# A change to a kernel

A Trainium2 kernel in Tile. Each change is traced through the code before it is run; then its result is given, and at the end why.

## The inputs

From the reference program:

~~~python
D_MODEL = 1024
BATCH = 1
SEQ = 512
DEPTH = 2
N_MIXERS = 2
N_HGRN_LAYERS = (DEPTH + 1) // 2
N_ATTN_LAYERS = DEPTH // 2
HGRN_EXPAND = 128
HGRN_HEADS = D_MODEL // HGRN_EXPAND
HGRN_KEY_DIM = HGRN_EXPAND
HGRN_VAL_DIM = D_MODEL // HGRN_HEADS
HGRN_QK_WIDTH = HGRN_HEADS * HGRN_KEY_DIM
HGRN_V_WIDTH = HGRN_HEADS * HGRN_VAL_DIM
HGRN_IN_WIDTH = 2 * HGRN_QK_WIDTH + 2 * HGRN_V_WIDTH
HGRN_CHUNK = 64
ATTN_HEAD_DIM = 128
DILATED_GROUPS = ((128, 1), (512, 4), (2048, 16))
HEADS_PER_GROUP = 4
N_GROUPS = len(DILATED_GROUPS)
ATTN_HEADS = HEADS_PER_GROUP * N_GROUPS
ATTN_WIDTH = ATTN_HEADS * ATTN_HEAD_DIM
ROPE_THETA = 10000.0
D_FF = ((8 * D_MODEL // 3 + 255) // 256) * 256
NORM_EPS = 1e-6
DEPTH_2 = 1
D_RNN = D_MODEL
RG_HEADS = 4
RG_BLOCK = D_RNN // RG_HEADS
RG_C = 8.0
CONV4_WIDTH = 4
D_CONV = D_MODEL
CONV3_WIDTH = 3
D_FF_2 = ((8 * D_MODEL + 3 * 256 - 1) // (3 * 256)) * 256
PLE_DIM = 256
EPS = 1e-6
W_IN = sum(IN_SPLITS)
_drawn_inputs = setup_inputs
def setup_inputs(seed=0):
    out = dict(first_inputs(seed))
    for name, value in second_inputs(seed + 1).items():
        if name != "x":
            out[name + "_2"] = value
    return out
def setup_inputs(seed=0):
    import zlib
    import numpy as np
    out = dict(_drawn_inputs(seed))
    spreads = {}
    factors = {'hgrn_out_norm': 3.08,
     'b_rg_r_2': 61.482,
     'b_rg_i_2': 32.893,
     'g_ple_2': 7.301,
     'norm_ffn': 3.586,
     'attn_w_qkv': 3.229,
     'attn_w_out': 3.226}
    for name, (base, spread) in spreads.items():
        noise = np.random.default_rng([zlib.crc32(name.encode()), seed]).standard_normal(out[name].shape)
        drawn = base * np.exp(spread * noise) if base else spread * noise
        out[name] = __import__('jax').numpy.asarray(drawn.astype(out[name].dtype))
    for name, factor in factors.items():
        out[name] = (out[name] * factor).astype(out[name].dtype)
    return out
~~~

## The kernel

This version passes the check below.

~~~python
from contextlib import ExitStack
import concourse.bass as bass
import concourse.tile as tile
from concourse import mybir
from concourse._compat import with_exitstack
F32 = mybir.dt.float32
F32R = mybir.dt.float32r
U8 = mybir.dt.uint8
AF = mybir.ActivationFunctionType
ALU = mybir.AluOpType
AX = mybir.AxisListType
P = 128
T = 512
NB = T // P
D = 1024
KD = D // P
DFF = 2816
KF = DFF // P
EPS = 1e-6
NEG = -1e30
HEADS = 8
DILS = (1, 4, 16)
ASCALE = 128 ** -0.5
_VEC = {}
_nv = 0
for _name, _n in (
    ("norm_mix", 16), ("norm_ffn", 16), ("lb", 24), ("final_norm", 8), ("g_mix", 8),
    ("conv4_w", 32), ("conv4_b", 8), ("b_r", 8), ("b_i", 8), ("lam", 8), ("conv3_w", 24),
    ("g_ffn", 8), ("g_ple", 8), ("g_final", 8), ("out_norm", 1),
):
    _VEC[_name] = (_nv, _n)
    _nv += _n
NVEC = _nv
def weave(*gens):
    live = [[g, 0, n] for g, n in gens]
    while live:
        e = min(live, key=lambda e: (e[1] + 0.5) / e[2])
        if next(e[0], live) is live:
            live.remove(e)
        e[1] += 1
def run(gen, steps=None):
    if steps is None:
        for _ in gen:
            pass
    else:
        for _ in range(steps):
            next(gen, None)
def chain(*gens):
    for g in gens:
        yield from g
@with_exitstack
def model(ctx: ExitStack, tc: tile.TileContext, a: dict, out: bass.AP):
    nc = tc.nc
    const = ctx.enter_context(tc.tile_pool(name="const", bufs=1))
    wp = ctx.enter_context(tc.tile_pool(name="wp", bufs=1))
    act = ctx.enter_context(tc.tile_pool(name="act", bufs=1))
    sm = ctx.enter_context(tc.tile_pool(name="sm", bufs=1))
    psp = ctx.enter_context(tc.tile_pool(name="psp", bufs=8, space=bass.MemoryType.PSUM))
    V, S, G, PE = nc.vector, nc.scalar, nc.gpsimd, nc.tensor
    def t2k(dt=F32, name="t"):
        return act.tile([P, T], dt, tag="t", name=name, bufs=57)
    def small(n, tag, bufs=2):
        return sm.tile([P, n], F32, tag=tag, name=tag, bufs=bufs)
    def psum(name="ps"):
        return psp.tile([P, T], F32, tag="ps", name=name)
    def f(x):
        return x.bitcast(F32)
    vec = const.tile([P, NVEC], F32, name="vec")
    nc.sync.dma_start(vec, a["vec"])
    h = [t2k(name="h") for _ in range(KD)]
    raw0 = [wp.tile([P, KD * P], F32, tag="raw", name="raw", bufs=3) for _ in range(2)]
    for k in range(KD):
        if k % 4 == 0:
            for i in range(2):
                c = slice(k * P, (k + 4) * P)
                nc.sync.dma_start(raw0[i][:, c], a["hgrn_fq"][0, :, i * KD * P + k * P:i * KD * P + (k + 4) * P])
                if i == 0 and k == 0:
                    nc.sync.dma_start(h[0], a["xT"][0])
        if k:
            nc.sync.dma_start(h[k], a["xT"][k])
    pin = tc.keep_in_program_order
    def par(name, i=0, n=1):
        o = _VEC[name][0] + i
        return vec[:, o:o + n]
    ident = const.tile([P, P], F32, name="ident")
    nc.sync.dma_start(ident, a["ident"])
    masks = const.tile([P, 7, 64], F32, name="masks")
    nc.sync.dma_start(masks, a["hmask"])
    ones = const.tile([P, P], F32, name="ones")
    G.memset(ones, 1.0)
    nhalf = const.tile([P, NB], F32, name="nhalf")
    G.memset(nhalf, -0.5)
    def weights(src, n, shape):
        size = shape[0] * shape[1]
        raw = wp.tile([P, n * size], F32, tag="raw", name="raw", bufs=3)
        if len(src.shape) == 3:
            nc.sync.dma_start(raw.rearrange("p (n x) -> p n x", n=n), src.rearrange("n p x -> p n x"))
        else:
            nc.sync.dma_start(raw, src)
        got = []
        for i in range(n):
            x = raw[:, i * size:(i + 1) * size]
            hi = wp.tile([P, size], F32R, tag="hi", name="whi", bufs=4)
            S.copy(hi, x)
            lo = wp.tile([P, size], F32R, tag="lo", name="wlo", bufs=4)
            V.tensor_sub(lo, x, f(hi))
            got.append([t.rearrange("p (k m) -> p k m", k=shape[0]) for t in (hi, lo)])
        return got
    def mm3(ps, wh, wl, xh, xl, start, stop):
        PE.matmul(ps, wh, xh, start=start, stop=False)
        PE.matmul(ps, wh, xl, start=False, stop=False)
        PE.matmul(ps, wl, xh, start=False, stop=stop)
    def group(items, xs, *cuts):
        n = len(xs)
        at = (0, *cuts, n)
        for lo, hi in zip(at[:-1], at[1:]):
            for ps, w in items:
                for k in range(lo, hi):
                    per = n // (len(w) // 2)
                    wh, wl = w[2 * (k // per):2 * (k // per) + 2]
                    mm3(ps, wh[:, k % per], wl[:, k % per], xs[k][0], xs[k][1], k == 0, k == n - 1)
                    yield
    def split(src, name="u"):
        hi = t2k(F32R, name + "h")
        S.copy(hi, src)
        lo = t2k(F32R, name + "l")
        V.tensor_sub(lo, src, f(hi))
        return hi, lo
    def split_scaled(src, scale, name="u", pin=lambda x: x):
        hi = t2k(F32R, name + "h")
        pin(S.activation(hi, src, AF.Copy, scale=scale))
        lo = t2k(F32R, name + "l")
        pin(V.scalar_tensor_tensor(lo, src, scale, f(hi), op0=ALU.mult, op1=ALU.subtract))
        return hi, lo
    def rstd_of(ss, n, tag, width):
        ms = small(width, tag + "m")
        V.tensor_scalar(ms, ss, 1.0 / n, EPS, op0=ALU.mult, op1=ALU.add)
        r = small(width, tag + "r")
        G.tensor_tensor(r, ms, nhalf[:, :width], op=ALU.pow)
        return r
    class Norm:
        def __init__(self, gains=None):
            self.gains, self.u, self.acc, self.pre, self.acc2 = gains, [], None, None, None
        def feed(self, k, x):
            self.part(k, x)
            self.square(x, k)
        def part(self, k, x):
            if self.gains is not None:
                self.u.append(split_scaled(x, self.gains[:, k:k + 1]))
        def add_square(self, acc, x, scale=1.0):
            sq = t2k(name="sq")
            S.activation(sq, x, AF.Square, scale=scale)
            if acc is None:
                return sq
            n = t2k(name="acc")
            V.tensor_add(n, acc, sq)
            return n
        def square(self, x, k):
            self.acc = self.add_square(self.acc, x)
            if self.pre is not None:
                self.acc2 = self.add_square(self.acc2, x, self.pre[:, k:k + 1])
        def total(self, acc):
            ps = psum("psn")
            for b in range(NB):
                PE.matmul(ps[:, b:b + 1], acc[:, b * P:(b + 1) * P], ones[:, 0:1], start=True, stop=True)
            return ps[:, 0:NB]
        def diag(self, r):
            dg = t2k(name="dg")
            for b in range(NB):
                V.tensor_scalar(dg[:, b * P:(b + 1) * P], ident, r[:, b:b + 1], None, op0=ALU.mult)
            return dg
        def mean(self):
            self.r = rstd_of(self.total(self.acc), D, "rms", NB)
            if self.pre is not None:
                v = small(NB, "rms_v")
                V.tensor_mul(v, self.total(self.acc2), self.r)
                v2 = small(NB, "rms_v2")
                V.tensor_mul(v2, v, self.r)
                r2 = rstd_of(v2, D, "rms2", NB)
                rr = small(NB, "rms_rr")
                V.tensor_mul(rr, self.r, r2)
                self.dg1, self.r = self.r, rr
            self.dg = self.diag(self.r)
        def spread(self, keep=True):
            ps = psum("psR")
            PE.matmul(ps, ones, self.dg, start=True, stop=True)
            if keep:
                self.R = t2k(name="R")
                S.copy(self.R, ps)
            else:
                self.R = ps
    def with_norm(gen, norm, wait=20, more=7):
        run(gen, wait)
        norm.mean()
        run(gen, more)
        norm.spread()
        run(gen)
    def add_to(hs, k, ps, nxt=None):
        n = t2k(name="h")
        V.tensor_add(n, hs[k], ps)
        hs[k] = n
        if nxt:
            nxt.feed(k, n)
    def scaled(ps, by, name):
        t = t2k(name=name)
        V.tensor_mul(t, ps, by)
        return t
    def hgrn(nxt):
        nm = Norm(par("norm_mix", 0, 8))
        w = [[wp.tile([P, KD * P], F32R, tag=t, name="w" + t, bufs=4) for t in ("hi", "lo")] for _ in range(2)]
        def part(i, k):
            c = slice(k * P, (k + 4) * P)
            pin(S.copy(w[i][0][:, c], raw0[i][:, c]))
            pin(V.tensor_sub(w[i][1][:, c], raw0[i][:, c], f(w[i][0][:, c])))
        for k in range(KD):
            if k % 4 == 0:
                part(0, k)
            nm.u.append(split_scaled(h[k], par("norm_mix", k), pin=pin))
            if k % 4 == 0:
                part(1, k)
        u = nm.u
        w = [[t.rearrange("p (k m) -> p k m", k=KD) for t in x] for x in w]
        ps2 = psum("psf"), psum("psq")
        run(group(list(zip(ps2, w)), u, *range(1, KD)))
        for k in range(KD):
            nm.square(h[k], k)
        lg = [par("lb", 8 * i, 8) for i in range(3)]
        mx = small(8, "lbm", 1)
        pin(V.tensor_max(mx, lg[0], lg[1]))
        mx2 = small(8, "lbm2", 1)
        V.tensor_max(mx2, mx, lg[2])
        e = small(24, "lbe", 1)
        for i in range(3):
            V.tensor_sub(e[:, 8 * i:8 * i + 8], lg[i], mx2)
        e2 = small(24, "lbe2", 1)
        S.activation(e2, e, AF.Exp)
        den = small(8, "lbd", 1)
        V.tensor_add(den, e2[:, 0:8], e2[:, 8:16])
        den2 = small(8, "lbd2", 1)
        V.tensor_add(den2, den, e2[:, 16:24])
        rec = small(8, "lbr", 1)
        V.reciprocal(rec, den2)
        lb = small(8, "lb", 1)
        V.tensor_mul(lb, e2[:, 0:8], rec)
        c2 = small(8, "c2", 1)
        V.tensor_scalar(c2, lb, -0.5, 0.5, op0=ALU.mult, op1=ALU.add)
        c1 = small(8, "c1", 1)
        V.tensor_add(c1, lb, c2)
        nc2 = small(8, "nc2", 1)
        V.tensor_scalar(nc2, c2, -1.0, None, op0=ALU.mult)
        mask4 = const.tile([P, 7, 256], U8, name="mask4")
        vals, gates, yTs = {}, {}, {}
        ys = [None] * HEADS
        def values(c):
            pss = [psum(f"psv{b}") for b in range(NB)]
            for kh in range(2):
                w = weights(a["hgrn_i"][c, kh], 2, (2, T))
                for k in range(4 * kh, 4 * kh + 4):
                    hi, lo = w[k // 2 % 2]
                    for b in range(NB):
                        uh, ul = (x[:, b * P:(b + 1) * P] for x in u[k])
                        PE.matmul(pss[b], uh, hi[:, k % 2, :], start=k == 0, stop=False)
                        PE.matmul(pss[b], uh, lo[:, k % 2, :], start=False, stop=False)
                        PE.matmul(pss[b], ul, hi[:, k % 2, :], start=False, stop=k == KD - 1)
                        yield
            for b in range(NB):
                v = t2k(name="v")
                S.activation(v, pss[b], AF.Copy, scale=nm.r[:, b:b + 1])
                vals[c, b] = v
        def right(x, m):
            return x.rearrange("p (n two m) -> p n two m", two=2, m=m)[:, :, 1, :]
        def left(x, m):
            return x.rearrange("p (n two m) -> p n two m", two=2, m=m)[:, :, 0, :]
        def front(hd, psf, psq):
            f1 = scaled(psf, nm.R, "f1")
            th = t2k(name="th")
            S.activation(th, f1, AF.Tanh, scale=0.5)
            fg = t2k(name="fg")
            V.tensor_scalar(fg, th, c2[:, hd:hd + 1], c1[:, hd:hd + 1], op0=ALU.mult, op1=ALU.add)
            kB = t2k(name="kB")
            V.tensor_scalar(kB, th, nc2[:, hd:hd + 1], c2[:, hd:hd + 1], op0=ALU.mult, op1=ALU.add)
            q1 = scaled(psq, nm.R, "q1")
            q = t2k(name="q")
            S.activation(q, q1, AF.Silu)
            return q, kB, fg
        heads = {}
        def head_qf(hd, done=True):
            w = weights(a["hgrn_fq"][hd], 2, (KD, P))
            psf = psum("psf")
            yield from group([(psf, w[0])], u)
            psq = psum("psq")
            yield from group([(psq, w[1])], u)
            heads[hd] = front(hd, psf, psq) if done else (psf, psq)
        def grow(A, kB, tot, m):
            n = T // (2 * m)
            tv = tot.rearrange("p (n two) -> p n two", two=2)
            V.tensor_mul(right(A, m), right(A, m), tv[:, :, 0:1].to_broadcast([P, n, m]))
            V.tensor_mul(left(kB, m), left(kB, m), tv[:, :, 1:2].to_broadcast([P, n, m]))
        def head_scores(hd):
            q, kB, fg = heads.pop(hd)
            ps = psum("psd")
            for b in range(NB):
                c = slice(b * P, (b + 1) * P)
                PE.matmul(ps[:, c], kB[:, c], q[:, c], start=True, stop=True)
            sc = t2k(name="sc")
            V.tensor_mul(sc.rearrange("p (b t) -> p b t", b=NB), ps.rearrange("p (b t) -> p b t", b=NB),
                         ident.unsqueeze(1).to_broadcast([P, NB, P]))
            A = t2k(name="A")
            V.tensor_mul(A, q, fg)
            yield
            tot = fg
            m = 1
            for lv in range(7):
                ps = psum("psl")
                for b in range(NB):
                    c = slice(b * P, (b + 1) * P)
                    PE.matmul(ps[:, b * 64:(b + 1) * 64].rearrange("p (n m) -> p n m", m=m), kB[:, c],
                              right(A[:, c], m), start=True, stop=True)
                grow(A, kB, tot, m)
                nt = sm.tile([P, T // (2 * m)], F32, tag=f"tot{lv}", name=f"tot{lv}", bufs=2)
                V.tensor_mul(nt, tot[:, 0::2], tot[:, 1::2])
                tot = nt
                V.copy_predicated(right(sc, m), mask4[:, lv].rearrange("p (n m) -> p n m", m=m),
                                  ps[:, 0:256].rearrange("p (n m) -> p n m", m=m))
                m *= 2
                yield
            psa = psum("psa")
            for i, (s, t) in enumerate(((0, 1), (2, 3))):
                PE.matmul(psa[:, i * P:(i + 1) * P], kB[:, s * P:(s + 1) * P], A[:, t * P:(t + 1) * P],
                          start=True, stop=True)
            grow(A, kB, tot, m)
            sa = act.tile([P, 2 * P], F32, tag="sa", name="sa", bufs=2)
            S.copy(sa, psa[:, 0:2 * P])
            yield
            psb = psum("psb")
            for s in range(2):
                PE.matmul(psb[:, s * 256:(s + 1) * 256], kB[:, s * P:(s + 1) * P], A[:, 256:512],
                          start=True, stop=True)
            sb = t2k(name="sb")
            S.copy(sb, psb)
            heads[hd] = sc, sa, sb
            yield
        def head_out(hd):
            sc, sa, sb = heads.pop(hd)
            c, o = divmod(hd, 4)
            vv = [vals[c, b][:, o * P:(o + 1) * P] for b in range(NB)]
            ps = psum("pso")
            def parts(t):
                got = [(sc[:, t * P:(t + 1) * P], t)]
                if t in (1, 3):
                    got.append((sa[:, (t // 2) * P:(t // 2 + 1) * P], t - 1))
                if t >= 2:
                    for s in range(2):
                        got.append((sb[:, s * 256 + (t - 2) * P:s * 256 + (t - 1) * P], s))
                return got
            ss = small(NB, "oss")
            sq = t2k(name="osq")
            for t in range(NB):
                got = parts(t)
                for i, (w, s) in enumerate(got):
                    PE.matmul(ps[:, t * P:(t + 1) * P], w, vv[s], start=i == 0, stop=i == len(got) - 1)
                yield
            for t in range(NB):
                S.activation(sq[:, t * P:(t + 1) * P], ps[:, t * P:(t + 1) * P], AF.Square, accum_out=ss[:, t:t + 1])
            rs = rstd_of(ss, P, "on", NB)
            y = t2k(name="y")
            V.tensor_mul(y.rearrange("p (b v) -> p b v", b=NB), ps.rearrange("p (b v) -> p b v", b=NB),
                         rs.unsqueeze(2).to_broadcast([P, NB, P]))
            yield
            yield
            pt = psum("pst")
            for b in range(NB):
                PE.transpose(pt[:, b * P:(b + 1) * P], y[:, b * P:(b + 1) * P], ident)
            yT = t2k(name="yT")
            S.activation(yT, pt, AF.Copy, scale=par("out_norm"))
            yTs[hd] = yT
            merge(hd)
            yield
        def gate(hd):
            w = weights(a["hgrn_g"][hd], 1, (KD, P))
            ps = psum("psg")
            yield from group([(ps, w[0])], u)
            g1 = scaled(ps, nm.R, "g1")
            gs = t2k(name="gs")
            S.activation(gs, g1, AF.Silu)
            gates[hd] = gs
            merge(hd)
        def merge(hd):
            if hd in yTs and hd in gates:
                z = t2k(name="z")
                V.tensor_mul(z, yTs.pop(hd), gates.pop(hd))
                ys[hd] = split(z, "y")
        with_norm(head_qf(1, False), nm, 6, 6)
        heads[0] = front(0, *ps2)
        heads[1] = front(1, *heads[1])
        pin(V.tensor_copy(mask4.rearrange("p l (b x) -> p l b x", b=NB), masks.unsqueeze(2).to_broadcast([P, 7, NB, 64])))
        weave((head_scores(0), 11), (head_scores(1), 11),
              (chain(values(0), head_qf(2), head_qf(3), values(1)), 96))
        weave((head_scores(2), 11), (head_scores(3), 11), (chain(head_out(0), head_out(1)), 14),
              (chain(head_qf(4), head_qf(5), gate(0), gate(1)), 48))
        weave((head_scores(4), 11), (head_scores(5), 11), (chain(head_out(2), head_out(3)), 14),
              (chain(head_qf(6), head_qf(7), gate(2), gate(3)), 48))
        weave((head_scores(6), 11), (head_scores(7), 11), (chain(head_out(4), head_out(5)), 14),
              (chain(*[gate(i) for i in range(4, 8)]), 32))
        last = chain(head_out(6), head_out(7))
        items = []
        for mp in range(2):
            w = weights(a["hgrn_out"][mp], 2, (KD, P))
            items += [(psum("psm"), w[i]) for i in range(2)]
        class Ys:
            def __len__(self):
                return KD
            def __getitem__(self, k):
                return ys[k]
        weave((group(items, Ys(), KD - 2), 32), (last, 19))
        for m in range(4):
            add_to(h, m, items[m][0], nxt)
        for mp in range(2, 4):
            w = weights(a["hgrn_out"][mp], 2, (KD, P))
            for i in range(2):
                ps = psum("psm")
                run(group([(ps, w[i])], ys))
                add_to(h, 2 * mp + i, ps, nxt)
    def ffn(hs, nm, w_in, w_down, nxt, between=None):
        u = nm.u
        hid = []
        def hidden(psg, psu):
            g1 = scaled(psg, nm.R, "g1")
            gs = t2k(name="gs")
            S.activation(gs, g1, AF.Silu)
            u1 = scaled(psu, nm.R, "u1")
            z = t2k(name="hid")
            V.tensor_mul(z, u1, gs)
            hid.append(z)
        items = []
        for j in range(2):
            w = weights(a[w_in][j], 2, (KD, P))
            items += [(psum("psgu"), w[i]) for i in range(2)]
        with_norm(group(items, u, 4), nm)
        for j in range(2):
            hidden(items[2 * j][0], items[2 * j + 1][0])
        first = {}
        for j in range(2, KF):
            w = weights(a[w_in][j], 2, (KD, P))
            psg, psu = psum("psg"), psum("psu")
            run(group([(psg, w[0])], u))
            run(group([(psu, w[1])], u))
            if j == KF - 1:
                for k in range(2):
                    first[k] = split(hid[k], "hd")
            hidden(psg, psu)
        due = []
        for mh in range(2):
            pss = [psum(f"psd{i}") for i in range(4)]
            w = {}
            for k in range(KF):
                if k % 4 == 0:
                    n = min(2, (KF - k) // 2)
                    got = weights(a[w_down][mh, k // 2:k // 2 + n], n, (2, T))
                    for i in range(n):
                        w[k // 2 + i] = got[i]
                hi, lo = w[k // 2]
                xh, xl = first.pop(k, None) or split(hid[k], "hd")
                for m in range(4):
                    c = slice(m * P, (m + 1) * P)
                    mm3(pss[m], hi[:, k % 2, c], lo[:, k % 2, c], xh, xl, k == 0, k == KF - 1)
                if due and k % 3 == 2:
                    add_to(hs, *due.pop(0), nxt)
            due += [(4 * mh + m, pss[m]) for m in range(4)]
            if mh == 0:
                for k in range(2):
                    first[k] = split(hid[k], "hd")
                if between:
                    between()
        for m, ps in due:
            add_to(hs, m, ps)
        for m, _ in due:
            nxt.part(m, hs[m])
        for m, _ in due:
            nxt.square(hs[m], m)
    def attention(nm, nxt):
        ropes = const.tile([P, 2, T], F32, name="ropes")
        pin(nc.sync.dma_start(ropes, a["rope"]))
        amask = const.tile([P, 3, P], F32, name="amask")
        pin(nc.sync.dma_start(amask, a["amask"]))
        maskr = const.tile([P, 3, P], F32R, name="maskr")
        pin(S.copy(maskr, amask))
        identr = const.tile([P, P], F32R, name="identr")
        pin(S.copy(identr, ident))
        u = nm.u
        def order(x, dil):
            return x.rearrange("p (j r) -> p r j", r=dil)
        def roped(ps, dil, name):
            t1 = t2k(name="t1")
            V.tensor_mul(t1, ps, cs[0])
            t2 = t2k(name="t2")
            V.tensor_mul(t2[0:64], ps[64:128], cs[1][64:128])
            V.tensor_mul(t2[64:128], ps[0:64], cs[1][0:64])
            o = t2k(name=name)
            V.tensor_add(o.rearrange("p (r j) -> p r j", r=dil), order(t1, dil), order(t2, dil))
            return o
        cs, qk, pr, st = [], {}, {}, {}
        def pair(j):
            w = weights(a["attn_qk"][j], 2, (KD, P))
            return [(psum("psqk"), w[i]) for i in range(2)]
        def rope_pair(j, items):
            qk[j] = roped(items[0][0], DILS[j // 4], "Q"), roped(items[1][0], DILS[j // 4], "K")
        def pairs(g):
            for j in range(4 * g, 4 * g + 4):
                items = pair(j)
                yield from group(items, u)
                rope_pair(j, items)
        def by_head(x):
            return x.rearrange("p (h s) -> p h s", h=4)
        def scores(g):
            for b in range(NB):
                st[g, b] = sm.tile([P, 2, 4], F32, tag=f"st{g}{b}", name=f"st{g}{b}")
                units = [(b, 0 if g < 2 else 2)] + ([(b - 1, 1)] if g == 0 and b else [])
                pss = []
                for s, mk in units:
                    ps = psum("pss")
                    PE.matmul(by_head(ps), identr, maskr[:, mk].unsqueeze(1).to_broadcast([P, 4, P]),
                              start=True, stop=False)
                    for i in range(4):
                        q, k = qk[4 * g + i]
                        PE.matmul(ps[:, i * P:(i + 1) * P], q[:, b * P:(b + 1) * P], k[:, s * P:(s + 1) * P],
                                  start=False, stop=i == 3)
                    pss.append(ps)
                    yield
                m, l = st[g, b][:, 0, :], st[g, b][:, 1, :]
                V.reduce_max(m, by_head(pss[0]), axis=AX.X)
                if len(units) > 1:
                    m2 = small(4, "mx2")
                    V.reduce_max(m2, by_head(pss[1]), axis=AX.X)
                    V.tensor_max(m, m, m2)
                nb = small(4, "nb")
                V.tensor_scalar(nb, m, -ASCALE, None, op0=ALU.mult)
                ls = [l] + [small(4, "l2") for _ in units[1:]]
                for (s, _), ps, ll in zip(units, pss, ls):
                    p = t2k(name="prob")
                    for i in range(4):
                        S.activation(p[:, i * P:(i + 1) * P], ps[:, i * P:(i + 1) * P], AF.Exp, scale=ASCALE,
                                     bias=nb[:, i:i + 1], accum_out=ll[:, i:i + 1])
                    pr.setdefault((g, b), []).append((s, p))
                if len(units) > 1:
                    V.tensor_add(l, l, ls[1])
        ctok = {}
        def stats():
            nat = {}
            for w in range(2):
                for g, dil in enumerate(DILS):
                    ps = psum("psst")
                    for b in range(NB):
                        PE.transpose(ps[0:4, b * P:(b + 1) * P], st[g, b][:, w, :], ident)
                    nat[w, g] = t2k(name="nat")[0:4]
                    S.copy(nat[w, g].rearrange("p (j r) -> p j r", r=dil), ps[0:4].rearrange("p (r j) -> p j r", r=dil))
                    yield
            top = t2k(name="top")[0:4]
            V.tensor_max(top, nat[0, 0], nat[0, 1])
            V.tensor_max(top, top, nat[0, 2])
            den = t2k(name="den")[0:4]
            for g in range(3):
                V.tensor_sub(nat[0, g], nat[0, g], top)
                S.activation(nat[0, g], nat[0, g], AF.Exp, scale=ASCALE)
                V.tensor_mul(nat[1, g], nat[1, g], nat[0, g])
            V.tensor_add(den, nat[1, 0], nat[1, 1])
            V.tensor_add(den, den, nat[1, 2])
            for _ in range(12):
                yield
            ps = psum("psc")
            for w in range(2):
                for g, dil in enumerate(DILS):
                    x = nat[0, g] if w == 0 else den
                    if dil > NB:
                        y = t2k(name="nato")[0:4]
                        S.copy(y.rearrange("p (r j) -> p r j", r=dil), order(x, dil))
                        x, dil = y, 1
                    x = order(x, dil)
                    for b in range(NB):
                        c = 4 * (12 * w + NB * g + b)
                        xx = x[:, b, :] if dil == NB else x[:, 0, b * P:(b + 1) * P]
                        PE.transpose(ps[:, c:c + 4], xx, ident[0:4, 0:4])
                    yield
            rec = small(48, "rec", 1)
            V.reciprocal(rec, ps[:, 48:96])
            ct = small(48, "ctok", 1)
            V.tensor_mul(ct, ps[:, 0:48], rec)
            ctok[0] = ct
        vt = {}
        def values():
            for hp in range(6):
                w = weights(a["attn_v"][hp], 2, (KD, P))
                for i in range(2):
                    hd = 2 * hp + i
                    dil = DILS[hd // 4]
                    ps = psum("psv")
                    yield from group([(ps, w[i])], u)
                    vf = t2k(name="vf")
                    V.tensor_mul(vf.rearrange("p (r j) -> p r j", r=dil), order(ps, dil), order(nm.R, dil))
                    late.append((hd, vf))
                    if len(late) > 1:
                        turn()
            turn()
        late = []
        def turn():
            hd, vf = late.pop(0)
            pt = psum("psvt")
            for b in range(NB):
                PE.transpose(pt[:, b * P:(b + 1) * P], vf[:, b * P:(b + 1) * P], ident)
            v = t2k(name="vt")
            S.copy(v, pt)
            vt[hd] = v
        os = [None] * 12
        def outs(g):
            dil = DILS[g]
            pts = {}
            for b in range(NB):
                for s, p in pr.pop((g, b)):
                    x = t2k(name="pn")
                    c = ctok[0][:, (g * NB + b) * 4:(g * NB + b) * 4 + 4]
                    V.tensor_mul(by_head(x), by_head(p), c.unsqueeze(2).to_broadcast([P, 4, P]))
                    pt = psum("pspt")
                    for i in range(4):
                        PE.transpose(pt[:, i * P:(i + 1) * P], x[:, i * P:(i + 1) * P], ident)
                    y = t2k(name="pT")
                    S.copy(y, pt)
                    pts.setdefault(b, []).append((s, y))
                    yield
            for i in range(4):
                ps = psum("pso")
                v = vt.pop(4 * g + i)
                for b in range(NB):
                    for n, (s, y) in enumerate(pts[b]):
                        PE.matmul(ps[:, b * P:(b + 1) * P], v[:, s * P:(s + 1) * P],
                                  y[:, i * P:(i + 1) * P], start=n == 0, stop=n == len(pts[b]) - 1)
                src = ps.rearrange("p (r j) -> p j r", r=dil)
                oh = t2k(F32R, "oh")
                S.copy(oh.rearrange("p (j r) -> p j r", r=dil), src)
                ol = t2k(F32R, "ol")
                V.tensor_sub(ol.rearrange("p (j r) -> p j r", r=dil), src, f(oh).rearrange("p (j r) -> p j r", r=dil))
                os[4 * g + i] = oh, ol
                yield
        items = pair(0) + pair(1)
        with_norm(group(items, u, 4), nm)
        for i in range(2):
            cs.append(t2k(name="cs"))
            V.tensor_mul(cs[i], ropes[:, i, :], nm.R)
        for j in range(2):
            rope_pair(j, items[2 * j:2 * j + 2])
        for j in range(2, 4):
            items = pair(j)
            run(group(items, u))
            rope_pair(j, items)
        weave((pairs(1), 64), (scores(0), 7))
        weave((pairs(2), 64), (scores(1), 4))
        vg = values()
        sg = chain(scores(2), stats(), outs(0), outs(1))
        run(vg, 3)
        weave((vg, 93), (sg, 4 + 24 + 11 + 8))
        class Os:
            def __len__(self):
                return 12
            def __getitem__(self, k):
                return os[k]
        items = []
        for m in range(2):
            w = weights(a["attn_out"][m], 2, (6, P))
            items.append((psum("psm"), w[0] + w[1]))
        weave((group(items, Os(), 8), 24), (outs(2), 10))
        for m in range(2):
            add_to(h, m, items[m][0], nxt)
        for m in range(2, KD):
            w = weights(a["attn_out"][m], 2, (6, P))
            ps = psum("psm")
            run(group([(ps, w[0] + w[1])], os))
            add_to(h, m, ps, nxt)
    def hybrid_norm():
        gg = small(8, "gg", 1)
        V.tensor_mul(gg, par("final_norm", 0, 8), par("g_mix", 0, 8))
        n = Norm(gg)
        n.pre = par("final_norm", 0, 8)
        return n
    def hybrid(n1, nxt):
        lam = par("lam", 0, 8)
        ab = small(8, "sp_a", 1)
        pin(V.tensor_scalar(ab, lam, -1.0, None, op0=ALU.mult))
        V.tensor_tensor(ab, ab, lam, op=ALU.min)
        z = small(8, "sp_z", 1)
        pin(S.activation(z, ab, AF.Exp))
        d = small(8, "sp_d", 1)
        V.tensor_scalar(d, z, 2.0, None, op0=ALU.add)
        V.reciprocal(d, d)
        w = small(8, "sp_w", 1)
        V.tensor_mul(w, z, d)
        w2 = small(8, "sp_w2", 1)
        V.tensor_mul(w2, w, w)
        s = small(8, "sp_s", 1)
        G.memset(s, 2.0 / 17)
        for n in (15, 13, 11, 9, 7, 5, 3, 1):
            V.tensor_mul(s, s, w2)
            V.tensor_scalar(s, s, 2.0 / n, None, op0=ALU.add)
        V.tensor_mul(s, s, w)
        neg = small(8, "sp_n", 1)
        V.tensor_scalar(neg, lam, -1.0, 0.0, op0=ALU.mult, op1=ALU.max)
        sp2 = small(8, "sp2", 1)
        V.tensor_add(sp2, s, neg)
        V.tensor_scalar(sp2, sp2, 2.0, None, op0=ALU.mult)
        sp4 = small(8, "sp4", 1)
        V.tensor_scalar(sp4, sp2, -2.0, None, op0=ALU.mult)
        hb = small(16, "hb", 1)
        V.tensor_scalar(hb[:, 0:8], par("b_r", 0, 8), 0.5, None, op0=ALU.mult)
        V.tensor_scalar(hb[:, 8:16], par("b_i", 0, 8), 0.5, None, op0=ALU.mult)
        u = n1.u
        fac = {}
        def stream(name, c):
            w = weights(a["w2_" + name][c], 2, (KD, P))
            return [(psum("ps_" + name), w[i]) for i in range(2)]
        def go(name, c):
            items = stream(name, c)
            run(group(items, u))
            return [ps for ps, _ in items]
        xc, us, hs = {}, {}, {}
        def padded(name):
            xp = act.tile([P, T + 4], F32, tag="xp", name=name, bufs=2)
            G.memset(xp[:, 0:4], 0.0)
            return xp
        def rnn_in(c, pss):
            for i in range(2):
                j = 2 * c + i
                xp = padded("xp")
                V.tensor_mul(xp[:, 4:T + 4], pss[i], fac["R"])
                y = t2k(name="xc")
                V.tensor_scalar(y, xp[:, 4:T + 4], par("conv4_w", 24 + j), par("conv4_b", j),
                                op0=ALU.mult, op1=ALU.add)
                for k in range(3):
                    V.scalar_tensor_tensor(y, xp[:, 1 + k:T + 1 + k], par("conv4_w", 8 * k + j), y,
                                           op0=ALU.mult, op1=ALU.add)
                xc[j] = y
                us[j] = split(y, "xc")
        def gates(c):
            w = weights(a["w2_rg"][c], 2, (2, 2 * P))
            tg = []
            for which in range(2):
                hi, lo = w[which]
                for i in range(2):
                    ps = psum("ps_rg")
                    for k in range(2):
                        cc = slice(i * P, (i + 1) * P)
                        mm3(ps, hi[:, k, cc], lo[:, k, cc], us[2 * c + k][0], us[2 * c + k][1], k == 0, k == 1)
                    t = t2k(name="tg")
                    j = 2 * c + i
                    S.activation(t, ps, AF.Tanh, scale=0.5, bias=hb[:, 8 * which + j:8 * which + j + 1])
                    tg.append(t)
            tps, das = [], []
            for i in range(2):
                j = 2 * c + i
                tp = t2k(name="tp")
                S.activation(tp, tg[i], AF.Tanh, scale=sp2[:, j:j + 1], bias=sp2[:, j:j + 1])
                tps.append(tp)
                da = t2k(name="da")
                S.activation(da, tg[i], AF.Exp, scale=sp4[:, j:j + 1], bias=sp4[:, j:j + 1])
                das.append(da)
            for i in range(2):
                S.activation(tps[i], tps[i], AF.Sqrt, scale=0.25)
            for i in range(2):
                j = 2 * c + i
                gx = t2k(name="gx")
                V.scalar_tensor_tensor(gx, tg[2 + i], 1.0, xc.pop(j), op0=ALU.add, op1=ALU.mult)
                V.scalar_tensor_tensor(tps[i], das[i], 1.0, tps[i], op0=ALU.add, op1=ALU.mult)
                V.tensor_mul(gx, gx, tps[i])
                hs[j] = t2k(name="hs")
                V.tensor_tensor_scan(hs[j], das[i], gx, 0.0, op0=ALU.mult, op1=ALU.add)
                us.pop(j)
        def conv_in(pc, px, c):
            got = []
            for i in range(2):
                j = 2 * c + i
                c1 = scaled(pc[i], fac["RS"], "c1")
                xp = padded("cx")
                V.tensor_mul(xp[:, 4:T + 4], px[i], c1)
                y = t2k(name="cv")
                V.tensor_scalar(y, xp[:, 4:T + 4], par("conv3_w", 16 + j), None, op0=ALU.mult)
                for k in range(2):
                    V.scalar_tensor_tensor(y, xp[:, 2 + k:T + 2 + k], par("conv3_w", 8 * k + j), y,
                                           op0=ALU.mult, op1=ALU.add)
                V.tensor_mul(y, y, fac["R"])
                got.append(y)
            return got
        ms = [None] * 8
        rx0, cc0 = stream("rnn_x", 0), stream("conv_c", 0)
        g = chain(group(rx0 + cc0, u, 4))
        run(g, 20)
        n1.mean()
        run(g, 9)
        n1.spread()
        run(g)
        fac["R"] = n1.R
        fac["RS"] = t2k(name="RS")
        V.tensor_mul(fac["RS"], fac["R"], fac["R"])
        rx1, cx0 = stream("rnn_x", 1), stream("conv_x", 0)
        run(group(rx1 + cx0, u))
        rnn_in(0, [ps for ps, _ in rx0])
        pc = [ps for ps, _ in cc0]
        px = [ps for ps, _ in cx0]
        rnn_in(1, [ps for ps, _ in rx1])
        for c in range(4):
            cv = conv_in(pc, px, c)
            pb = go("conv_b", c)
            for i in range(2):
                V.tensor_mul(cv[i], pb[i], cv[i])
            gates(c)
            pg = go("gate_conv", c)
            for i in range(2):
                g1 = scaled(pg[i], fac["R"], "g1")
                S.activation(g1, g1, AF.Tanh, scale=0.5)
                V.scalar_tensor_tensor(cv[i], g1, 1.0, cv[i], op0=ALU.add, op1=ALU.mult)
            if c < 2:
                rnn_in(c + 2, go("rnn_x", c + 2))
            py = go("rnn_y", c)
            yr = []
            for i in range(2):
                y1 = scaled(py[i], fac["R"], "y1")
                S.activation(y1, y1, AF.Gelu_apprx_tanh)
                V.tensor_mul(y1, y1, hs.pop(2 * c + i))
                yr.append(y1)
            pr = go("gate_rnn", c)
            for i in range(2):
                g1 = scaled(pr[i], fac["R"], "g2")
                S.activation(g1, g1, AF.Tanh, scale=0.5)
                V.scalar_tensor_tensor(yr[i], g1, 1.0, yr[i], op0=ALU.add, op1=ALU.mult)
                m = t2k(name="mg")
                V.tensor_add(m, yr[i], cv[i])
                V.tensor_scalar(m, m, 0.5, None, op0=ALU.mult)
                ms[2 * c + i] = split(m, "mg")
            if c < 3:
                pc = go("conv_c", c + 1)
                px = go("conv_x", c + 1)
        dg = n1.diag(n1.dg1)
        ps = psum("psR1")
        PE.matmul(ps, ones, dg, start=True, stop=True)
        x2 = []
        for k in range(KD):
            n = t2k(name="x2")
            V.scalar_tensor_tensor(n, h[k], par("final_norm", k), ps, op0=ALU.mult, op1=ALU.mult)
            x2.append(n)
        items = []
        for mp in range(2):
            w = weights(a["w2_out"][mp], 2, (KD, P))
            items += [(psum("psm"), w[i]) for i in range(2)]
        run(group(items, ms, 6))
        for m in range(4):
            add_to(x2, m, items[m][0], nxt)
        for mp in range(2, 4):
            w = weights(a["w2_out"][mp], 2, (KD, P))
            for i in range(2):
                ps = psum("psm")
                run(group([(ps, w[i])], ms))
                add_to(x2, 2 * mp + i, ps, nxt)
        return x2
    pt = []
    def ple_in():
        for k in range(2):
            p = t2k(name="p")
            pin(nc.sync.dma_start(p, a["pT"][k]))
            pt.append(split(p, "p"))
    def ple(x, nm, nxt):
        wpl = []
        for half in range(2):
            wh, wl = weights(a["w_ple"][half], 1, (2, T))[0]
            for m in range(4):
                ps = psum("pspl")
                for k in range(2):
                    c = slice(m * P, (m + 1) * P)
                    mm3(ps, wh[:, k, c], wl[:, k, c], pt[k][0], pt[k][1], k == 0, k == 1)
                e = t2k(name="pe")
                S.activation(e, ps, AF.Copy, scale=0.5)
                wpl.append(e)
        def merge(m, ps):
            g1 = scaled(ps, nm.R, "g1")
            S.activation(g1, g1, AF.Tanh, scale=0.5)
            e = t2k(name="ge")
            V.scalar_tensor_tensor(e, g1, 1.0, wpl[m], op0=ALU.add, op1=ALU.mult)
            n = t2k(name="h")
            V.tensor_add(n, x[m], e)
            x[m] = n
            nxt.feed(m, n)
        items = []
        for mp in range(2):
            w = weights(a["w_ple_gate"][mp], 2, (KD, P))
            items += [(psum("psgt"), w[i]) for i in range(2)]
        with_norm(group(items, nm.u, 4), nm, 10, 6)
        for m in range(4):
            merge(m, items[m][0])
        for mp in range(2, 4):
            w = weights(a["w_ple_gate"][mp], 2, (KD, P))
            for i in range(2):
                ps = psum("psgt")
                run(group([(ps, w[i])], nm.u))
                merge(2 * mp + i, ps)
    n_ffn0 = Norm(par("norm_ffn", 0, 8))
    hgrn(n_ffn0)
    n_att = Norm(par("norm_mix", 8, 8))
    ffn(h, n_ffn0, "ffn_in0", "ffn_down0", n_att)
    n_ffn1 = Norm(par("norm_ffn", 8, 8))
    attention(n_att, n_ffn1)
    n_hyb = hybrid_norm()
    ffn(h, n_ffn1, "ffn_in1", "ffn_down1", n_hyb)
    n_ffn2 = Norm(par("g_ffn", 0, 8))
    x = hybrid(n_hyb, n_ffn2)
    n_ple = Norm(par("g_ple", 0, 8))
    ffn(x, n_ffn2, "gate_up2", "down2", n_ple, ple_in)
    n_fin = Norm()
    ple(x, n_ple, n_fin)
    n_fin.mean()
    n_fin.spread(keep=False)
    for k in range(KD):
        o = t2k(name="o")
        V.scalar_tensor_tensor(o, x[k], par("g_final", k), n_fin.R, op0=ALU.mult, op1=ALU.mult)
        (nc.sync if k % 2 else nc.scalar).dma_start(out[k], o)
def _cols(w, mc=P, n=2):
    k, m = w.shape
    return w.reshape(k // P, P, m // (n * mc), n, mc).transpose(2, 1, 3, 0, 4).reshape(m // (n * mc), P, -1)
def _rows(w, mc, kt):
    k, n = w.shape
    return w.reshape(k // (P * kt), kt, P, n // mc, mc).transpose(3, 0, 2, 1, 4).reshape(n // mc, k // (P * kt), P, -1)
def _pairs(w1, w2):
    import numpy as np
    k, n = w1.shape
    w = np.stack([w1.reshape(k, n // P, P), w2.reshape(k, n // P, P)], axis=2).reshape(k, 2 * n)
    return _cols(w)
def _vec(v):
    v = v.reshape(-1, P)
    return v.T
def _constants():
    import numpy as np
    ident = np.eye(P, dtype=np.float32)
    s, t = np.arange(P)[:, None], np.arange(P)[None, :]
    hmask = np.zeros((P, 7, 64), np.float32)
    for lv in range(7):
        m = 1 << lv
        rt = np.array([x for x in range(P) if (x // m) % 2])[None, :]
        hmask[:, lv] = ((s // (2 * m) == rt // (2 * m)) & ((s // m) % 2 == 0)).astype(np.float32)
    q, k = s, t
    am = np.stack([k <= q, k >= q, (k // 32 == q // 32) & (k <= q)], axis=1)
    amask = np.where(am, np.float32(0), np.float32(NEG)).astype(np.float32)
    inv = (1.0 / (np.float32(10000.0) ** (np.arange(0, P, 2, dtype=np.float32) / np.float32(P)))).astype(np.float32)
    ang = inv[:, None] * np.arange(T, dtype=np.float32)[None, :]
    c, sn = np.cos(ang).astype(np.float32), np.sin(ang).astype(np.float32)
    rope = np.stack([np.concatenate([c, c]), np.concatenate([sn, -sn])], axis=1)
    return {"ident": ident, "hmask": hmask, "amask": amask, "rope": rope}
def _arrays(i):
    import numpy as np
    g = {}
    g["xT"] = i["x"][0].T.reshape(KD, P, T)
    g["pT"] = i["p_2"][0, 0].T.reshape(2, P, T)
    w = i["hgrn_w_in"][0]
    q, fg, v, gt = (w[:, n * D:(n + 1) * D] for n in range(4))
    g["hgrn_fq"] = _pairs(fg, q)
    g["hgrn_i"] = _rows(v, T, 4)
    g["hgrn_g"] = _cols(gt, n=1)
    g["hgrn_out"] = _cols(i["hgrn_w_out"][0])
    w = i["attn_w_qkv"][0]
    n = w.shape[1] // 3
    g["attn_qk"] = _pairs(w[:, :n], w[:, n:2 * n])
    g["attn_v"] = _cols(w[:, 2 * n:])
    g["attn_out"] = _cols(i["attn_w_out"][0], n=1)
    for l in range(2):
        g[f"ffn_in{l}"] = _pairs(i["ffn_w_in"][l][:, :DFF], i["ffn_w_in"][l][:, DFF:])
        g[f"ffn_down{l}"] = _rows(i["ffn_w_down"][l], T, 2)
    w = i["w_in_2"][0]
    for n, name in enumerate(("rnn_x", "rnn_y", "conv_b", "conv_c", "conv_x", "gate_rnn", "gate_conv")):
        g["w2_" + name] = _cols(w[:, n * D:(n + 1) * D])
    rg = np.concatenate([i["w_rg_r_2"][0], i["w_rg_i_2"][0]], axis=2)
    g["w2_rg"] = np.stack([_cols(x, 2 * P)[0] for x in rg])
    g["w2_out"] = _cols(i["w_out_2"][0])
    g["gate_up2"] = _pairs(i["w_gate_up_2"][0][:, :DFF], i["w_gate_up_2"][0][:, DFF:])
    g["down2"] = _rows(i["w_down_2"][0], T, 2)
    g["w_ple_gate"] = _cols(i["w_ple_gate_2"][0])
    g["w_ple"] = _rows(i["w_ple_2"][0], T, 2)[:, 0]
    src = {
        "norm_mix": i["norm_mix"], "norm_ffn": i["norm_ffn"], "lb": i["hgrn_lb_logits"],
        "final_norm": i["final_norm"], "g_mix": i["g_mix_2"], "conv4_w": i["conv4_w_2"], "conv4_b": i["conv4_b_2"],
        "b_r": i["b_rg_r_2"], "b_i": i["b_rg_i_2"], "lam": i["lru_lambda_2"], "conv3_w": i["conv3_w_2"],
        "g_ffn": i["g_ffn_2"], "g_ple": i["g_ple_2"], "g_final": i["g_final_2"], "out_norm": i["hgrn_out_norm"],
    }
    g["vec"] = np.concatenate([_vec(src[n]) for n in _VEC], axis=1)
    g.update(_constants())
    return {n: np.ascontiguousarray(x) for n, x in g.items()}
def kernel(**inputs):
    import numpy as np
    import concourse.bacc as bacc
    from concourse.bass_utils import run_bass_kernel_spmd
    nc = bacc.Bacc("TRN2", target_bir_lowering=False, num_devices=1)
    host = _arrays({n: np.asarray(x) for n, x in inputs.items()})
    arrays, args = {}, {}
    for n, x in host.items():
        arrays[f"in_{n}"] = x
        args[n] = nc.dram_tensor(f"in_{n}", x.shape, mybir.dt.from_np(x.dtype), kind="ExternalInput").ap()
    out = nc.dram_tensor("out_0", (KD, P, T), F32, kind="ExternalOutput").ap()
    with tile.TileContext(nc) as tc:
        model(tc, args, out)
    r = run_bass_kernel_spmd(nc, [arrays], core_ids=[0])
    got = r.results[0]["out_0"]
    return np.ascontiguousarray(got.reshape(D, T).T)[None]
~~~

## The check

Each version is built for the chip and then run in the instruction-level simulator with its race detector on. The run must end, and the outputs must be finite and agree with the reference within bounds. A version can fail by a data race, a semaphore race, a deadlock, NaN or inf, wrong values, a read of memory that it has not written, or a refusal by the build. The simulator fills memory that was never written with NaN and refuses most reads of bytes that still belong to an earlier tile. Tile gives a tile its slot at its first write; tiles of one tag take their slots in the order in which the code first writes them, while other ready work may be reordered; a deadlock over slots is found when the kernel is built. The race detector takes semaphore waits and drains, with what follows from them, as order. Queue order serves between TensorE's matmuls and transposes, except in the row-tile case below; on another engine it does not order a compute instruction's write after an earlier compute instruction's read, whatever the distance. It also counts as data races, when nothing orders them, two engines on one PSUM bank and 32-partition quadrant, reads included; two matmuls from different row tiles of one tiling mode into one bank and quadrant; and two Pool instructions in which different Q7 cores both read or both write the same 16 partitions, the cores being counted from each operand's start partition. A wait on an engine's compute instruction covers its earlier compute instructions. Most reads of SBUF or PSUM bytes last written under another tensor's name are refused, padding included.

## Change 1, to the kernel above

~~~diff
--- before.py
+++ after.py
@@ -45,6 +45,9 @@
     else:
         for _ in range(steps):
             next(gen, None)
+def until(gen, steps):
+    for _ in range(steps):
+        yield next(gen)
 def chain(*gens):
     for g in gens:
         yield from g
@@ -390,12 +393,13 @@
                 z = t2k(name="z")
                 V.tensor_mul(z, yTs.pop(hd), gates.pop(hd))
                 ys[hd] = split(z, "y")
-        with_norm(head_qf(1, False), nm, 6, 6)
+        va = values(0)
+        with_norm(chain(head_qf(1, False), until(va, 10)), nm, 16, 6)
         heads[0] = front(0, *ps2)
         heads[1] = front(1, *heads[1])
         pin(V.tensor_copy(mask4.rearrange("p l (b x) -> p l b x", b=NB), masks.unsqueeze(2).to_broadcast([P, 7, NB, 64])))
         weave((head_scores(0), 11), (head_scores(1), 11),
-              (chain(values(0), head_qf(2), head_qf(3), values(1)), 96))
+              (chain(va, head_qf(2), head_qf(3), values(1)), 86))
         weave((head_scores(2), 11), (head_scores(3), 11), (chain(head_out(0), head_out(1)), 14),
               (chain(head_qf(4), head_qf(5), gate(0), gate(1)), 48))
         weave((head_scores(4), 11), (head_scores(5), 11), (chain(head_out(2), head_out(3)), 14),
@@ -787,6 +791,7 @@
                 got.append(y)
             return got
         ms = [None] * 8
+        x2 = []
         rx0, cc0 = stream("rnn_x", 0), stream("conv_c", 0)
         g = chain(group(rx0 + cc0, u, 4))
         run(g, 20)
@@ -832,17 +837,17 @@
                 V.tensor_add(m, yr[i], cv[i])
                 V.tensor_scalar(m, m, 0.5, None, op0=ALU.mult)
                 ms[2 * c + i] = split(m, "mg")
+            if c == 1:
+                dg = n1.diag(n1.dg1)
+                ps = psum("psR1")
+                PE.matmul(ps, ones, dg, start=True, stop=True)
+                for k in range(KD):
+                    n = t2k(name="x2")
+                    V.scalar_tensor_tensor(n, h[k], par("final_norm", k), ps, op0=ALU.mult, op1=ALU.mult)
+                    x2.append(n)
             if c < 3:
                 pc = go("conv_c", c + 1)
                 px = go("conv_x", c + 1)
-        dg = n1.diag(n1.dg1)
-        ps = psum("psR1")
-        PE.matmul(ps, ones, dg, start=True, stop=True)
-        x2 = []
-        for k in range(KD):
-            n = t2k(name="x2")
-            V.scalar_tensor_tensor(n, h[k], par("final_norm", k), ps, op0=ALU.mult, op1=ALU.mult)
-            x2.append(n)
         items = []
         for mp in range(2):
             w = weights(a["w2_out"][mp], 2, (KD, P))
~~~

### Trace

1. Hunks, in order.
- Hunk 1 adds `until(gen, steps)`, a generator that yields `next(gen)` a fixed number of times. It touches no buffer.
- Hunk 2 creates `va = values(0)` early, replaces `with_norm(head_qf(1, False), nm, 6, 6)` by `with_norm(chain(head_qf(1, False), until(va, 10)), nm, 16, 6)`, and lets the weave finish `va` with a count of 86. It touches PSUM tag "ps" (8 slots), weight tags "raw", "hi" and "lo", and tag "t".
- Hunk 3 puts `x2 = []` before the streams in `hybrid`.
- Hunk 4 moves the `diag`, the `psR1` matmul and the eight `x2` writes from after the loop to `c == 1`. It touches tags "ps" and "t", and reads `h`, `n1.dg1` and `vec`.

2. Hunk 1 and the counts. `values` yields once per (k, b): 8 × 4 = 32 times. `until(va, 10)` takes 10, so `next(gen)` never meets exhaustion, and 22 remain. The weave's chain then has 22 + 16 + 16 + 32 = 86 yields, which is the new constant. The generator object survives the pause because only `until` ends, not `va`. Nothing is wrong here.

3. Hunk 2, PSUM before the norm. `ps2 = psum("psf"), psum("psq")` is written by `run(group(list(zip(ps2, w)), u, ...))`. Its readers are in `heads[0] = front(0, *ps2)`, through `scaled(psf, nm.R, "f1")` and `scaled(psq, nm.R, "q1")`. So these two banks are held until `nm.R` exists. Held: 2.

4. Hunk 2, `run(gen, wait)` with wait 16. `head_qf(1, False)` runs `group([(psf, w[0])], u)`, 8 yields, then `group([(psq, w[1])], u)`, 8 yields. The sixteenth `next` stops at psq's k = 7. Since `done` is False, the banks are only stored, `heads[1] = (psf, psq)`, and are read by `front(1, *heads[1])`, again through `nm.R`. Held: 4.

5. `norm.mean()`. `total` writes `psn`, the fifth bank, with four one-column matmuls. `rstd_of` reads it by `V.tensor_scalar(ms, ss, ...)`; `self.pre` is None, so there is no second total. The bank becomes free once that VectorE read is done, and the read waits for nothing new. `nm.r` and `nm.dg` follow from it.

6. `run(gen, more)` with more 6. Trip 17 resumes `head_qf`, which finishes, and enters `until(va, 10)`. `values(0)` makes four tiles and writes `pss[0]` at k = 0, b = 0.
- Trip 18 writes `pss[1]`, trip 19 `pss[2]`, trip 20 `pss[3]`.
- Trips 21 and 22 continue k = 1, b = 0 and 1.
Slots in order: psf0, psq0, psf1, psq1, psn, psv0, psv1, psv2 make 8. psv3 is the ninth and needs a released slot. psn is the only one that can be released, and it is, by step 5. Held after that: psf0, psq0, psf1, psq1, psv0 to psv3, which is all 8.

7. `norm.spread()`. It does `ps = psum("psR")`, `PE.matmul(ps, ones, self.dg, ...)`, then `self.R = t2k(name="R")` and `S.copy(self.R, ps)`. psR is the next first write of tag "ps" and needs one of the eight held banks. Which of them can be released without psR?
- psf0, psq0, psf1 and psq1 are released only by `scaled(..., nm.R, ...)`, and `nm.R` is copied out of psR. Closed off.
- psv0 to psv3 are released by `S.activation(v, pss[b], AF.Copy, scale=nm.r[:, b:b + 1])`. That needs `nm.r`, which exists, and the remaining matmuls up to k = 7.

8. Could the `values` matmuls and copies run ahead of psR? The matmuls write banks already held, so they are not first writes of "ps" and might be reordered. Their weights for kh = 1 take "hi"/"lo" slots of head 1, whose matmuls are done; that is no obstacle. The copies, however, each first-write `v = t2k(name="v")`, tag "t". In the code `R` is first-written, tag "t", in `spread`, before `front(0, ...)`'s `f1` and long before the v tiles. Tiles of one tag are first written in code order, so no v may take its slot before `R` is written. `R` waits for psR, psR waits for a bank, a psv bank waits for v, and v waits for `R`.

9. Checking that the cycle has no spare bank. In `hgrn`, the tag "ps" is declared with `bufs=8`, and PSUM has only 8 banks per partition of 2 KiB by the Trainium skill's PSUM page, which [P, 512] fp32 fills exactly. No earlier tile frees anything more, since before these tiles only `ps2` was made. For contrast, with the old 6 and 6 the norm ran when psf0, psq0, psf1 and at most psq1 were held, so psR had its room. The four value banks opened at trips 17 to 20, before `spread`, are what uses it up. Had `more` ended before trip 20, one bank would have stayed; with 6 it does not.

10. Does the order between psv3 and psR save it? Both are tag "ps", and psv3 comes first in the code at trip 20, so psR cannot overtake it. The wait is met on every schedule.

11. Hunk 3 and 4. The `c == 1` block sits after the gate_rnn consumers, with `go("conv_c", 2)` following. Live PSUM there: px and pc of c = 1 were consumed by `conv_in`, and the gate and y banks by their own readers; `rnn_in(3, ...)` came earlier in the trip. psR1 finds a bank, and is freed by the eight `scalar_tensor_tensor` reads. Each has one PSUM tensor input and an SBUF one, which VectorE allows.

12. Tag "t" in hunk 4: eight `x2` tiles replace the eight `h` tiles, whose last readers are these very writes, so the sum barely changes. `n1.dg1` was made in `n1.mean()` before the loop. `x2` is indexed later by `add_to(x2, m, ...)`, with all eight filled at c = 1. The reuse of names `n`, `k`, `ps` and `dg` in the loop hits no later read: `pr`, `m` and `py` are set again each trip. No fault found.

13. Weighing. The moved x2 block looks clean, and the counts agree. The hgrn norm has eight PSUM banks all waiting, directly or through tag "t" order, on the ninth tile psR. This is certain on every schedule, and the build should find it as a deadlock over slots, before any value is computed.

Verdict before the run: it deadlocks (chance of passing: 4 in 100).

### Result

The version deadlocked.

~~~text
DeadlockException: Deadlock detected!
Tile xp_10273 (needed by I-10274, InstMemset from kernel.py::729) is waiting for a slot of tag 'xp' (without tag= or offset=, a tile's tag is its name) of pool 'act' (bufs=2); all of that tag's slots are held by xp_10249, xp_10261.
Tile psR_357 (needed by I-358, InstMatmult from kernel.py::189) is waiting for a slot of tag 'ps' of pool 'psp' (bufs=8); all of that tag's slots are held by psf_146, psf_261, psq_147, psq_286, psv0_325, psv1_326, psv2_327, psv3_328.
Tile whi_770 (needed by I-771, InstTensorCopy from kernel.py::107) is waiting for a slot of tag 'hi' of pool 'wp' (bufs=4); all of that tag's slots are held by whi_542, whi_546, whi_654, whi_658.
Tile raw_1109 (needed by I-1110, InstDMACopy from kernel.py::102) is waiting for a slot of tag 'raw' (without tag= or offset=, a tile's tag is its name) of pool 'wp' (bufs=3); all of that tag's slots are held by raw_768, raw_860, raw_936.
If the tiles on a line above must be live at the same time, raise bufs= for their tag or give some of them another tag.
  line 1005, in kernel: with tile.TileContext(nc) as tc:
~~~

## Trying a fix

Steps 6 to 8 found this: psR_357 waits while psf_146, psf_261, psq_147, psq_286 and psv0_325 to psv3_328 hold all eight "ps" slots. The xp, hi and raw lines likely only queue behind it. A repair must write psR before psv3; ending `more` at trip 19 does that and keeps the early values.

~~~diff
--- before.py
+++ after.py
@@ -395,5 +395,5 @@
                 ys[hd] = split(z, "y")
         va = values(0)
-        with_norm(chain(head_qf(1, False), until(va, 10)), nm, 16, 6)
+        with_norm(chain(head_qf(1, False), until(va, 10)), nm, 16, 3)
         heads[0] = front(0, *ps2)
         heads[1] = front(1, *heads[1])
~~~

Trips 17 to 19 write psv0, psv1 and psv2, so seven banks stay held and psR takes the one psn gives back. Copying psR into R frees it for psv3, and R then lets `front` release the four head banks. The final `run(gen)` still takes all ten values steps, so 86 stands. The remaining risk is the moved x2 block, whose tag "t" total hardly changes because h is released as x2 fills. That weighs little. Chance of passing: 90 in 100.

The patched version passed the check.

The run confirms that `more` at 3 leaves psR a bank; the patched version was not run on a chip. It cures the fault for the check. Trips 20 to 22 now come after `spread`, which gives up that part of the fill before it. "A repair must write psR before psv3" is too strong: "ps" could instead keep a slot free by opening head 1's psq later. The final `run(gen)` takes seven of the ten `values` steps, since `more` took three; together they are the ten, so 86 stands. The moved `x2` block passed only together with the rest.

## Why change 1 failed

A slot of a tag comes back only when its holder's last access, read or write, has finished, and every tile of one tag is first written in code order. Both rules are Tile's; with eight banks in `psp`, they leave `spread()` nothing if all eight holders wait for `nm.R`, directly or through tag "t". Before the change, counts 6 and 6 held four banks at that point, and `values(0)` opened its banks only after `R` and the two `front` calls.

On a chip. The build stops while the instructions are being ordered, so no program exists and nothing reaches a chip.

The trace in hindsight. Steps 6 to 8 decided it, and they hold. Step 9 misplaces a declaration, since `bufs=8` stands on the pool `psp` in `model`, not in `hgrn`; its remark that one bank would have stayed had `more` ended before trip 20 is what the patched version bears out. The message does not name the `v` and `R` pair, so that leg rests on the code and Tile's order rule. The moved `x2` block, found clean in steps 11 and 12, stays in the patched version, which passed.

To carry over. When work is pulled ahead of a tile that releases held PSUM banks, count the banks first-written up to that tile, and check whether each holder's release needs that tile or a later tile of a shared tag.
